# A change to a kernel

A Trainium2 kernel in Tile. Each change is traced through the code before it is run; then its result is given, and at the end why.

## The inputs

From the reference program:

~~~python
D_MODEL = 2048
BATCH = 1
SEQ = 256
DEPTH = 2
PLE_DIM = 256
MIX_WIDTH = D_MODEL
NSA_HEADS = 16
NSA_KV_HEADS = 4
NSA_WIDTH = MIX_WIDTH // 2
NSA_HEAD_DIM = NSA_WIDTH // NSA_HEADS
NSA_KV_WIDTH = NSA_KV_HEADS * NSA_HEAD_DIM
CMP_LEN = 32
CMP_STRIDE = 16
SLC_BLOCK = 64
N_SELECT = 16
WINDOW = 512
Q_BLOCK = 128
LRU_WIDTH = MIX_WIDTH // 4
LRU_BLOCKS = 8
LRU_BLOCK_DIM = LRU_WIDTH // LRU_BLOCKS
CONV_WIDTH = 4
LRU_C = 8.0
GLA_WIDTH = MIX_WIDTH // 4
GLA_HEADS = 4
GLA_HEAD_DIM = GLA_WIDTH // GLA_HEADS
GLA_GATE_RANK = 16
GLA_GATE_TAU = 16.0
GLA_CHUNK = 64
D_FF = 4 * D_MODEL
EPS = 1e-6
NEG_INF = -1e30
IN_SIZES = (NSA_WIDTH, 6 * NSA_KV_WIDTH, 3 * NSA_HEADS,
            LRU_WIDTH, LRU_WIDTH,
            GLA_WIDTH, GLA_WIDTH, GLA_WIDTH, GLA_WIDTH, GLA_GATE_RANK)
D_IN = NSA_WIDTH + 6 * NSA_KV_WIDTH + 3 * NSA_HEADS + 2 * LRU_WIDTH + 4 * GLA_WIDTH + GLA_GATE_RANK
kernel_name = 'hybrid_nsa_rglru_gla_trunk'
~~~

The reference program's inputs, by name, type and shape:

~~~text
x: float32 [1, 256, 2048]
p: float32 [2, 1, 256, 256]
norm_mix_pre: float32 [2, 2048]
w_in: float32 [2, 2048, 5696]
nsa_cmp_w: float32 [2, 2, 2048, 64]
nsa_cmp_pe: float32 [2, 2, 32, 64]
lru_conv_w: float32 [2, 4, 512]
lru_conv_b: float32 [2, 512]
lru_wa: float32 [2, 8, 64, 64]
lru_ba: float32 [2, 512]
lru_wi: float32 [2, 8, 64, 64]
lru_bi: float32 [2, 512]
lru_lambda: float32 [2, 512]
gla_w_gate2: float32 [2, 16, 512]
gla_b_gate: float32 [2, 512]
gla_norm: float32 [2, 512]
w_out: float32 [2, 2048, 2048]
norm_mix_post: float32 [2, 2048]
norm_mlp_pre: float32 [2, 2048]
w_up: float32 [2, 2048, 8192]
w_down: float32 [2, 8192, 2048]
norm_mlp_post: float32 [2, 2048]
w_ple_gate: float32 [2, 2048, 2048]
w_ple: float32 [2, 256, 2048]
~~~

## The kernel

This version passes the check below.

~~~python
import math
from contextlib import ExitStack
import numpy as np
import concourse.bass as bass
import concourse.tile as tile
from concourse import mybir
from concourse._compat import with_exitstack
F32 = mybir.dt.float32
F32R = mybir.dt.float32r
U32 = mybir.dt.uint32
AF = mybir.ActivationFunctionType
ALU = mybir.AluOpType
AX = mybir.AxisListType
PSUM = bass.MemoryType.PSUM
P = 128
D = 2048
T = 256
DIN = 5696
DFF = 8192
NH = 16
PLE = 256
EPS = 1e-6
NEG = -1e30
Q0, KC0, VC0, KS0, VS0, KW0, VW0 = 0, 1024, 1280, 1536, 1792, 2048, 2304
G0, LX0, LY0, GQ0, GK0, GV0, GR0, Z0 = 2560, 2608, 3120, 3632, 4144, 4656, 5168, 5680
NBUF = 8
GRP = 4
NU = 24
NT2 = 9
NRAW = 4
RATE = 1.02
C_D, C_DC, C_SL, C_SLC, C_RV, C_GM, C_SM = 0, 256, 288, 352, 384, 386, 514
C_II = 770
C_ID = C_END = 834
def consts():
    c = np.zeros((P, C_END + P), np.float32)
    p = np.arange(P)
    slope = np.exp2(np.float32(-8.0) * np.arange(1, NH + 1, dtype=np.float32) / np.float32(NH)).astype(np.float32)
    c[:, C_ID:C_ID + P] = np.eye(P)
    c[:, C_II:C_II + 64] = np.concatenate([np.eye(64), np.eye(64)])
    c[:, C_D:C_D + 128] = p[None, :] - p[:, None] - 128
    c[:, C_D + 128:C_D + 256] = np.where(p[None, :] <= p[:, None], p[None, :] - p[:, None], NEG)
    for hf in range(2):
        t = p + 128 * hf
        d = t[:, None] - (16 * np.arange(15)[None, :] + 31)
        c[:, C_DC + 16 * hf:C_DC + 16 * hf + 15] = np.where(d >= 0, -d, NEG)
        c[:, C_DC + 16 * hf + 15] = 2 * NEG
        c[:, C_RV + hf] = (t >= 31)
    for cc in range(2):
        for f in range(4):
            for hf in range(2):
                for x in range(2):
                    sl = slope[8 * cc + 2 * f + x]
                    c[:, C_SL + (cc * 4 + f) * 8 + hf * 4 + x * 2:C_SL + (cc * 4 + f) * 8 + hf * 4 + x * 2 + 2] = sl
                    c[:, C_SLC + cc * 16 + hf * 8 + f * 2 + x] = sl
    c[:, C_GM:C_GM + P] = (p[:, None] <= p[None, :]) & (p[:, None] // 64 == p[None, :] // 64)
    c[:, C_SM:C_SM + 256] = (np.arange(256) % 64 != 0)[None, :]
    return c, slope
class Unit:
    def __init__(self, dmas, gz=None):
        self.dmas, self.gz = dmas, gz
class UT:
    def __init__(self, hi, lo):
        self.hi = [t.rearrange("p (k t) -> p k t", k=4) for t in hi]
        self.lo = [t.rearrange("p (k t) -> p k t", k=4) for t in lo]
    def get(self, kt, t0=0, t1=T):
        return self.hi[kt // 4][:, kt % 4, t0:t1], self.lo[kt // 4][:, kt % 4, t0:t1]
class UW:
    def __init__(self, units):
        self.raw = units
        self.u = [t.rearrange("p (k x t) -> p k x t", k=2, x=2) for t in units]
    def get(self, kt, t0=0, t1=T):
        u = self.u[kt // 2][:, kt % 2]
        return u[:, 0, t0:t1], u[:, 1, t0:t1]
    def both(self, kt):
        return self.raw[kt // 2][:, (kt % 2) * 512:(kt % 2) * 512 + 512]
class Trunk:
    def __init__(self, ctx, tc, a, depth, dbg=None):
        self.tc, self.nc, self.a, self.depth, self.dbg = tc, tc.nc, a, depth, dbg
        self.n = 0
        pool = lambda name, **k: ctx.enter_context(tc.tile_pool(name=name, bufs=1, **k))
        self.sb = pool("sb")
        self.ps = pool("ps", space=PSUM)
        self.cst()
        self.stream = []
        self.loaded = []
        self.bg = []
        self.nrm = [None, None]
        self.par = []
        self.credit = 0.0
    def nm(self, s):
        self.n += 1
        return f"{s}{self.n}"
    def st(self, shape, tag, bufs, dt=F32):
        return self.sb.tile(shape, dt, tag=tag, bufs=bufs, name=self.nm(tag))
    def unit(self, dt=F32):
        return self.st([P, 1024], "u", NU, dt)
    def t2(self, dt=F32):
        return self.st([P, 512], "t2", NT2, dt)
    def sm(self, w=8):
        return self.st([P, w], f"sm{w}", 16 if w <= 8 else 8)
    def acc(self):
        return self.ps.tile([P, 512], F32, tag="acc", bufs=4, name=self.nm("acc"))
    def sc(self):
        return self.ps.tile([P, 512], F32, tag="sc", bufs=2, name=self.nm("sc"))
    def tr(self):
        return self.ps.tile([P, 512], F32, tag="tr", bufs=2, name=self.nm("tr"))
    def dma(self, dst, src):
        self.nc.sync.dma_start(dst, src)
    def split(self, hi, lo, src):
        self.nc.scalar.copy(hi, src)
        self.nc.vector.tensor_sub(lo, src, hi.bitcast(F32))
    def tt(self, out, a, b, op=ALU.mult):
        self.nc.vector.tensor_tensor(out, a, b, op=op)
    def stt(self, out, a, s, b, op0=ALU.mult, op1=ALU.add):
        self.nc.vector.scalar_tensor_tensor(out, a, s, b, op0=op0, op1=op1)
    def ts(self, out, a, s1, s2=None, op0=ALU.mult, op1=ALU.add):
        if s2 is None:
            self.nc.vector.tensor_scalar(out, a, s1, None, op0=op0)
        else:
            self.nc.vector.tensor_scalar(out, a, s1, s2, op0=op0, op1=op1)
    def actf(self, out, a, f, **k):
        self.nc.scalar.activation(out, a, f, **k)
    def mm(self, out, l, r, start, stop):
        self.nc.tensor.matmul(out, l, r, start=start, stop=stop, skip_group_check=True)
    def cst(self):
        nc = self.nc
        self.c = self.sb.tile([P, C_END], F32, name="cst")
        self.id_ = self.sb.tile([P, P], F32, name="ident")
        self.dma(self.id_, self.a["cst"][:, C_ID:C_ID + P])
        self.ident = self.id_
        for _ in range(2):
            self.mm(self.sc(), self.id_, self.id_[:, None, :].to_broadcast([P, 4, P]), True, True)
        self.mhalf = self.sb.tile([P, 8], F32, name="mhalf")
        nc.gpsimd.memset(self.mhalf, -0.5)
    def cst2(self):
        nc, c = self.nc, self.c
        self.dma(c, self.a["cst"][:, 0:C_END])
        self.vc = self.sb.tile([P, 4, 2, 64], F32, name="vcmp")
        nc.gpsimd.memset(self.vc, 0.0)
    def ensure(self, i):
        nc = self.nc
        while len(self.loaded) <= min(i, len(self.stream) - 1):
            u = self.stream[len(self.loaded)]
            raw = self.st([P, 1024], "raw", NRAW)
            hi = self.st([P, 1024], "hi", NBUF, F32R)
            lo = self.st([P, 1024], "lo", NBUF, F32R)
            for dst, src in u.dmas:
                self.dma(dst(raw), src)
            if u.gz is None:
                self.split(hi, lo, raw)
            else:
                hv, lv = (x[:, 0:640].rearrange("p (k n) -> p k n", k=2) for x in (hi, lo))
                if u.gz[1] == 0:
                    self.gz = self.unit()
                    gzr = self.gz.rearrange("p (k n) -> p k n", k=16)
                    for o, c, n in ((0, Z0, 16), (16, G0, 48)):
                        self.dma(gzr[:, :, o:o + n],
                                 self.a["w_in"][u.gz[0]][:, c:c + n].rearrange("(k p) n -> p k n", p=P))
                gz = self.gz[:, u.gz[1] * 128:u.gz[1] * 128 + 128].rearrange("p (k n) -> p k n", k=2)
                self.split(hv[:, :, 0:256], lv[:, :, 0:256], raw[:, 0:512].rearrange("p (k n) -> p k n", k=2))
                self.split(hv[:, :, 256:320], lv[:, :, 256:320], gz)
            self.loaded.append((hi, lo))
    def pump(self, us):
        self.credit = min(self.credit + us * RATE, 4.0)
        while self.credit > 0 and self.bg:
            g = self.bg[0]
            try:
                self.credit -= next(g)
                if len(self.bg) > 1 and g in self.par:
                    self.bg.append(self.bg.pop(0))
            except StopIteration:
                self.bg.pop(0)
        if not self.bg:
            self.credit = 0.0
    def drain(self, gen):
        while gen in self.bg:
            try:
                next(self.bg[0])
            except StopIteration:
                self.bg.pop(0)
    def form_a(self, base, nu, k0, ut, evac, grp=1, kpu=2, w=512, ring=None):
        accs = [(ring or self.acc)() for _ in range(2)]
        self.ensure(base)
        for g in range(0, nu, grp):
            us = range(g, min(nu, g + grp))
            for hf in range(2):
                for u in us:
                    self.ensure(base + u)
                    hi, lo = self.loaded[base + u]
                    for k in range(kpu):
                        kt = k0 + kpu * u + k
                        uh, ul = ut.get(kt, hf * 128, hf * 128 + 128)
                        wh, wl = hi[:, k * w:k * w + w], lo[:, k * w:k * w + w]
                        last = u == nu - 1 and k == kpu - 1
                        o = accs[hf][:, 0:w]
                        self.mm(o, uh, wh, u == 0 and k == 0, False)
                        self.mm(o, uh, wl, False, False)
                        self.mm(o, ul, wh, False, last)
                    if hf:
                        self.ensure(base + u + NBUF)
                    self.pump(0.72 * kpu * w / 1024)
                if g + grp >= nu:
                    evac(hf, accs[hf])
    def banks(self, which):
        if which == "acc":
            return [self.acc() for _ in range(4)]
        return [self.sc(), self.sc(), self.tr(), self.tr()]
    def form_b(self, base, nu, ut, evac, w=256, which=None, dst=None):
        nf, kpu = w // 128, 1024 // w
        accs = [self.acc() for _ in range(nf)] if which is None else self.banks(which)
        self.ensure(base)
        for u in range(nu):
            self.ensure(base + u)
            hi, lo = self.loaded[base + u]
            for x in range(2):
                for f in range(nf):
                    o = accs[f]
                    for k in range(kpu):
                        kt = kpu * u + k
                        sl = slice(k * w + f * 128, k * w + f * 128 + 128)
                        last = u == nu - 1 and k == kpu - 1
                        if x == 0:
                            self.mm(o, hi[:, sl], ut.both(kt), u == 0 and k == 0, False)
                        else:
                            self.mm(o[:, 0:T], lo[:, sl], ut.get(kt)[0], False, last)
            self.ensure(base + u + NBUF)
            self.pump(1.4)
        for b in range(nf // 2):
            t = self.t2() if dst is None else dst
            for f in range(2):
                o, s = accs[2 * b + f], t[:, f * 256:f * 256 + 256]
                self.nc.scalar.copy(s, o[:, T:2 * T])
                self.tt(s, o[:, 0:T], s, ALU.add)
            if evac:
                evac(b, t)
    def var(self, ss, out, eps=EPS):
        s = self.sm()
        self.nc.vector.reduce_sum(s[:, 0:1], ss, axis=AX.X)
        self.ts(out, s[:, 0:1], 1.0 / D, eps)
    def rstd(self, ss, eps=EPS, keep=None):
        s = self.sm() if keep is None else keep
        self.var(ss, s[:, 0:1], eps)
        self.nc.gpsimd.tensor_tensor(s[:, 1:2], s[:, 0:1], self.mhalf[:, 0:1], op=ALU.pow)
        return s[:, 1:2]
    def sumsq(self, src, dst):
        j = self.t2()
        self.actf(j, src, AF.Square, accum_out=dst)
    def to_t(self, src, n, hf, ut):
        b = self.tr()
        for k in range(4):
            self.nc.tensor.transpose(b[:, k * 128:k * 128 + 128], src[:, k * 128:k * 128 + 128], self.ident)
        bv = b.rearrange("p (k t) -> p k t", k=4)
        sl = slice(hf * 128, hf * 128 + 128)
        for x in range(2):
            u = ut.u[2 * n + x]
            self.split(u[:, :, 0, sl], u[:, :, 1, sl], bv[:, 2 * x:2 * x + 2])
    def new_ut(self, n=8):
        return UW([self.unit(F32R) for _ in range(n)])
    def gain(self, name, i):
        g = [self.unit(), self.unit()]
        for k in range(2):
            self.dma(g[k], self.a[name][i, k * 1024:k * 1024 + 1024].partition_broadcast(P))
        return g
    @staticmethod
    def col(units, n):
        return units[n // 2][:, (n % 2) * 512:(n % 2) * 512 + 512]
    def pre_norm(self, hf, hg, ss, ut):
        self.nrm[hf] = self.st([P, 4], "nrm", 4)
        r = self.rstd(ss, keep=self.nrm[hf])
        for n in range(4):
            c = self.col(hg, n)
            self.ts(c, c, r)
            self.to_t(c, n, hf, ut)
    def plan(self):
        a = self.a
        s = self.stream
        self.base = {}
        def add(key, units):
            self.base[key] = len(s)
            s.extend(units)
        def std(w, r0, c0, n=8):
            return [Unit([(lambda x: x.rearrange("p (k n) -> p k n", k=2),
                           w[r0 + u * 256:r0 + u * 256 + 256, c0:c0 + 512].rearrange("(k p) n -> p k n", p=P))])
                    for u in range(n)]
        def narrow(w, c0):
            return [Unit([(lambda x: x.rearrange("p (k n) -> p k n", k=4),
                           w[u * 512:u * 512 + 512, c0:c0 + 256].rearrange("(k p) n -> p k n", p=P))])
                    for u in range(4)]
        for i in range(self.depth):
            w = a["w_in"][i]
            def cols(u, kpu, tot, o, c, n):
                return (lambda x: x[:, 0:kpu * tot].rearrange("p (k n) -> p k n", k=kpu)[:, :, o:o + n],
                        w[u * kpu * P:(u + 1) * kpu * P, c:c + n].rearrange("(k p) n -> p k n", p=P))
            add((i, "vw"), [Unit([cols(u, 4, 256, 0, VW0, 256)]) for u in range(4)])
            add((i, "vs"), [Unit([cols(u, 2, 256, 0, VS0, 256)], (i, u)) for u in range(8)])
            for b, c in enumerate((KC0, VC0)):
                add((i, "c", b), narrow(w, c))
            for b, c in enumerate((KS0, KW0)):
                add((i, "k", b), narrow(w, c))
            for c in range(4):
                add((i, "q", c), narrow(w, 256 * c))
            for key, c in (("gv", GV0), ("gr", GR0)):
                add((i, key), std(w, 0, c))
            for key, c in (("gk", GK0), ("gq", GQ0), ("lx", LX0), ("ly", LY0)):
                for b in range(2):
                    add((i, key, b), narrow(w, c + 256 * b))
            w = a["w_out"][i]
            for n in range(4):
                add((i, "o1", n), std(w, 0, n * 512, 4))
            for n in range(4):
                add((i, "o2", n), std(w, 1024, n * 512, 4))
            for n in range(2):
                add((i, "pl", n), std(a["w_ple"][i], 0, n * 512, 1))
            for r in range(4):
                for c in range(4):
                    add((i, "up", r, c), std(a["w_up"][i], 0, (r * 4 + c) * 512))
                for n in range(4):
                    add((i, "dn", r, n), std(a["w_down"][i], r * 2048, n * 512))
            for n in range(2, 4):
                add((i, "pl", n), std(a["w_ple"][i], 0, n * 512, 1))
            for n in range(4):
                add((i, "pg", n), std(a["w_ple_gate"][i], 0, n * 512))
    def load_params(self, i):
        a = self.a
        rows = self.st([P, P], "rows", 1)
        self.dma(rows[0:16], a["lru_conv_w"][i].rearrange("k (c p) -> (k c) p", p=P))
        for k, nme in enumerate(("lru_conv_b", "lru_ba", "lru_bi", "lru_lambda", "gla_b_gate")):
            self.dma(rows[16 + 4 * k:20 + 4 * k], a[nme][i].rearrange("(c p) -> c p", p=P))
        pe = a["nsa_cmp_pe"][i].rearrange("v (lp l) d -> (v lp) l d", l=2)
        self.dma(rows[36:68].rearrange("p (l d) -> p l d", l=2), pe)
        for l in range(2):
            self.dma(rows[68:100, 64 - l * 64:128 - l * 64], pe[:, l])
        return rows
    def params(self, rows):
        b = self.tr()
        self.nc.tensor.transpose(b[:, 0:100], rows[0:100], self.ident[0:100, 0:100])
        pc = self.st([P, 100], "pc", 2)
        self.nc.vector.tensor_copy(pc, b[:, 0:100])
        self.pc = pc
        self.cw = lambda k, c: pc[:, 4 * k + c:4 * k + c + 1]
        self.pe = lambda kv, sw: pc[:, 36 + 16 * kv + 32 * sw:52 + 16 * kv + 32 * sw]
        lam = pc[:, 28:32]
        w = self.st([P, 40], "lam", 2)
        ab, e, num, d, w2, acc, sp4 = (w[:, 4 * k:4 * k + 4] for k in range(7))
        hb = w[:, 28:36]
        self.actf(ab, lam, AF.Abs)
        self.actf(e, ab, AF.Exp, scale=-1.0)
        self.ts(d, e, 2.0, op0=ALU.add)
        self.nc.vector.reciprocal(d, d)
        self.tt(num, e, d)
        self.tt(w2, num, num)
        self.ts(acc, w2, 1.0 / 17)
        for m in (15, 13, 11, 9, 7, 5, 3):
            self.stt(acc, acc, 1.0 / m, w2, op0=ALU.add, op1=ALU.mult)
        self.stt(acc, acc, 1.0, num, op0=ALU.add, op1=ALU.mult)
        self.ts(ab, lam, -1.0, 0.0, op0=ALU.mult, op1=ALU.max)
        self.stt(sp4, acc, 2.0, ab, op0=ALU.mult, op1=ALU.add)
        self.ts(sp4, sp4, 4.0)
        self.ts(num, sp4, -1.0)
        self.ts(hb, pc[:, 20:28], 0.5)
        self.sp4, self.nsp4, self.hba, self.hbi = sp4, num, hb[:, 0:4], hb[:, 4:8]
    def layer(self, i, ut):
        nc, a = self.nc, self.a
        B = lambda *k: self.base[(i,) + k]
        wk = [self.unit(), self.unit()]
        for kv in range(2):
            self.dma(wk[kv].rearrange("p (l n) -> p l n", l=16),
                     a["nsa_cmp_w"][i, kv].rearrange("(l p) n -> p l n", p=P))
        v = self.unit().rearrange("p (h b n) -> p h b n", h=2, b=2)
        self.form_a(B("vw"), 4, 0, ut, lambda hf, acc: nc.scalar.copy(v[:, hf, 1], acc[:, 0:256]), 2, 4, 256)
        gt = self.st([P, 2, 48], "gt", 1)
        z = self.sm(32)
        def ev_vs(hf, acc):
            nc.scalar.copy(v[:, hf, 0], acc[:, 0:256])
            nc.vector.tensor_copy(z[:, hf * 16:hf * 16 + 16], acc[:, 256:272])
            self.actf(gt[:, hf], acc[:, 272:320], AF.Tanh, scale=0.5)
        rows = self.load_params(i)
        self.form_a(B("vs"), 8, 0, ut, ev_vs, 1, 2, 320)
        self.ts(gt, gt, 0.5, 0.5)
        gtv = self.st([P, 2, 16], "gtv", 1)
        self.tt(gtv, gt.rearrange("p h (n b) -> p h n b", b=3)[:, :, :, 0],
                self.c[:, C_RV:C_RV + 2, None].to_broadcast([P, 2, 16]))
        self.gt, self.gtv = gt, gtv
        gzt = self.st([16, T], "gzt", 1)
        b = self.tr()
        for hf in range(2):
            nc.tensor.transpose(b[0:16, hf * 128:hf * 128 + 128], z[:, hf * 16:hf * 16 + 16], self.ident)
        nc.scalar.copy(gzt, b[0:16, 0:T])
        kcu = self.unit()
        kc = kcu.rearrange("p (s c t) -> p s c t", s=2, c=2)
        for x in range(2):
            self.form_b(B("c", x), 4, ut, None, dst=kcu[:, x * 512:x * 512 + 512])
        self.params(rows)
        cm = {}
        self.bg.append(self.compress(kc, wk, cm))
        kh, kl = [], []
        for _ in range(2):
            t = self.unit(F32R)
            kh.append(t.rearrange("p (g b t) -> p g b t", g=2, b=2))
            t = self.unit(F32R)
            nc.gpsimd.memset(t.bitcast(F32)[64:128], 0.0)
            kl.append(t.rearrange("p (g b t) -> p g b t", g=2, b=2))
        def ev_k(b, acc):
            for c in range(2):
                for gp in range(2):
                    sl, so = slice(gp * 64, gp * 64 + 64), slice(64 - gp * 64, 128 - gp * 64)
                    pv = acc[sl, c * 256:c * 256 + 256]
                    nc.scalar.copy(kh[c][sl, gp, b], pv)
                    nc.vector.tensor_sub(kl[c][0:64, gp, b], pv, kh[c][sl, gp, b].bitcast(F32))
                    nc.scalar.copy(kh[c][so, gp, b], pv)
        for x in range(2):
            self.form_b(B("k", x), 4, ut, lambda b, t: ev_k(x, t))
        if self.dbg:
            for c in range(2):
                self.dbg("kh", [kh[c].rearrange("p g b t -> p (g b t)"), kl[c].rearrange("p g b t -> p (g b t)")])
        nhi = [self.unit(F32R) for _ in range(2)]
        nlo = [self.unit(F32R) for _ in range(2)]
        nsa = []
        for c in range(2):
            qa = [self.unit(F32R).rearrange("p (j t) -> p j t", j=4) for _ in range(2)]
            def ev_q(b, acc):
                for f in range(2):
                    for x in range(2):
                        j = 2 * f + x
                        s = float(np.float32(0.125) / self.slope[8 * c + 4 * b + j])
                        sl = slice(x * 64, x * 64 + 64)
                        pv = acc[sl, f * 256:f * 256 + 256]
                        nc.scalar.activation(qa[b][sl, j], pv, AF.Copy, scale=s)
                        if x:
                            nc.scalar.activation(qa[b][0:64, j], pv, AF.Copy, scale=s)
                        self.stt(qa[b][64:128, j], pv, s, qa[b][sl, j].bitcast(F32), op0=ALU.mult, op1=ALU.subtract)
            for x in range(2):
                self.form_b(B("q", 2 * c + x), 4, ut, lambda b, t: ev_q(x, t))
            if self.dbg:
                self.dbg("qa", [x.rearrange("p j t -> p (j t)") for x in qa])
            g = self.nsa(c, qa, kh, kl, v, cm, nhi[c], nlo[c])
            nsa.append(g)
            self.bg.append(g)
        gv = self.unit().rearrange("p (h n) -> p h n", h=2)
        self.form_a(B("gv"), 8, 0, ut, lambda hf, acc: nc.scalar.copy(gv[:, hf], acc))
        gg = self.unit().rearrange("p (h n) -> p h n", h=2)
        def ev_r(hf, acc):
            t = self.t2()
            self.actf(t, acc, AF.Tanh, scale=0.5)
            self.stt(gg[:, hf], t, 1.0, acc, op0=ALU.add, op1=ALU.mult)
        self.form_a(B("gr"), 8, 0, ut, ev_r)
        kt_, qt_ = self.unit(), self.unit()
        def proj(key, dst):
            for x in range(2):
                self.form_b(B(key, x), 4, ut, None, dst=dst[:, x * 512:x * 512 + 512])
        proj("gk", kt_)
        proj("gq", qt_)
        gl = []
        g_gla = self.gla(i, gzt, kt_, qt_, gv, gg, gl)
        self.bg.append(g_gla)
        xt = self.unit()
        proj("lx", xt)
        yt = self.unit()
        ll = []
        g_lru = self.lru(i, xt, yt, ll)
        self.bg.append(g_lru)
        self.par += [g_gla, g_lru]
        proj("ly", yt)
        for g in nsa:
            self.drain(g)
        mix = UT(nhi, nlo)
        pt = [self.t2(F32R).rearrange("p (k t) -> p k t", k=2) for _ in range(2)]
        for hf in range(2):
            praw = self.t2()[:, 0:256]
            self.dma(praw, a["p"][i, 0, hf * 128:hf * 128 + 128])
            b = self.tr()
            for k in range(2):
                nc.tensor.transpose(b[:, k * 128:k * 128 + 128], praw[:, k * 128:k * 128 + 128], self.ident)
            sl = slice(hf * 128, hf * 128 + 128)
            self.split(pt[0][:, :, sl], pt[1][:, :, sl], b[:, 0:256].rearrange("p (k t) -> p k t", k=2))
        class PT:
            def get(s, kt, t0, t1):
                return pt[0][:, kt, t0:t1], pt[1][:, kt, t0:t1]
        gpost = self.gain("norm_mix_post", i)
        y = [[self.unit(), self.unit()] for _ in range(2)]
        for n in range(4):
            self.form_a(B("o1", n), 4, 0, mix, lambda hf, acc: nc.scalar.copy(self.col(y[hf], n), acc))
        self.drain(g_gla)
        self.drain(g_lru)
        (ghi, glo), (lhi, llo) = gl, ll
        mix = UT(nhi + [lhi, ghi], nlo + [llo, glo])
        if self.dbg:
            self.dbg("mixhi", [nhi[0], nhi[1], lhi, ghi])
            self.dbg("mixlo", [nlo[0], nlo[1], llo, glo])
        gpre = self.gain("norm_mlp_pre", i)
        ss = [self.sm(4) for _ in range(2)]
        u2 = self.new_ut()
        def post(hf, n, acc, gpost, y, ss):
            yc = self.col(y[hf], n)
            self.tt(yc, acc, yc, ALU.add)
            self.sumsq(yc, ss[hf][:, n:n + 1])
            self.tt(yc, yc, self.col(gpost, n))
        epsc = [self.st([P, 1], "epsc", 2) for _ in range(2)]
        def ev_o2(hf, acc):
            with self.tc.high_priority():
                post(hf, n, acc, gpost, y, ss)
                if n == 3:
                    r = self.rstd(ss[hf])
                    nr = self.nrm[hf]
                    for m in range(4):
                        h = self.h[hf][m]
                        self.stt(h, self.col(y[hf], m), r, h)
                        t = self.t2()
                        self.stt(t, h, nr[:, 1:2], self.col(gpre, m), op0=ALU.mult, op1=ALU.mult)
                        self.to_t(t, m, hf, u2)
        def finish_norm():
            for hf in range(2):
                s2, v = self.sm(4), self.sm()
                for m in range(4):
                    self.sumsq(self.h[hf][m], s2[:, m:m + 1])
                self.var(s2, v[:, 0:1])
                nc.vector.reciprocal(v[:, 1:2], self.nrm[hf][:, 0:1])
                self.tt(v[:, 2:3], v[:, 0:1], v[:, 1:2])
                self.stt(epsc[hf], v[:, 2:3], EPS, v[:, 2:3], op0=ALU.mult, op1=ALU.mult)
        for n in range(4):
            self.form_a(B("o2", n), 4, 8, mix, ev_o2, GRP if n == 3 else 1)
        if self.dbg:
            self.dbg("h1", [self.h[hf][n] for hf in range(2) for n in range(4)])
        pp = [[self.unit(), self.unit()] for _ in range(2)]
        def ple(n):
            def ev(hf, acc):
                with self.tc.high_priority():
                    nc.scalar.mul(self.col(pp[hf], n), acc, 0.5)
            self.form_a(B("pl", n), 1, 0, PT(), ev)
        ple(0)
        ple(1)
        y = [[self.unit(), self.unit()] for _ in range(2)]
        ss = [self.sm(4) for _ in range(2)]
        for r in range(4):
            hid = self.new_ut()
            for c in range(4):
                def ev_up(b, t):
                    self.stt(t, t, 0.0, t, op0=ALU.max, op1=ALU.mult)
                    u = hid.u[2 * c + b]
                    self.split(u[:, :, 0], u[:, :, 1], t.rearrange("p (k t) -> p k t", k=2))
                if r == 0 and c == 0:
                    def ev_up0(hf, acc):
                        rl, sq = self.t2(), self.t2()
                        self.actf(rl, acc, AF.Relu)
                        self.tt(sq, rl, rl)
                        self.to_t(sq, 0, hf, hid)
                    self.form_a(B("up", r, c), 8, 0, u2, ev_up0, GRP)
                else:
                    self.form_b(B("up", r, c), 8, u2, ev_up, 512, "sc" if (r > 0) == (c % 2 == 0) else "acc")
            if r == 0:
                finish_norm()
            if r == 3:
                gpost = self.gain("norm_mlp_post", i)
                u3 = self.new_ut()
            for n in range(4):
                def ev_dn(hf, acc):
                    yc = self.col(y[hf], n)
                    if r == 0:
                        nc.scalar.copy(yc, acc)
                    elif r < 3:
                        self.tt(yc, acc, yc, ALU.add)
                    else:
                        with self.tc.high_priority():
                            post(hf, n, acc, gpost, y, ss)
                            if n == 3:
                                rs = self.rstd(ss[hf], epsc[hf])
                                for m in range(4):
                                    h = self.h[hf][m]
                                    self.stt(h, self.col(y[hf], m), rs, h)
                                    self.to_t(h, m, hf, u3)
                self.form_a(B("dn", r, n), 8, 0, hid, ev_dn, GRP if r == 3 and n == 3 else 1,
                            ring=(self.sc, self.tr)[n] if r > 0 and n < 2 else self.acc)
        ple(2)
        ple(3)
        if self.dbg:
            self.dbg("h2", [self.h[hf][n] for hf in range(2) for n in range(4)])
        last = i == self.depth - 1
        ss = [self.sm(4) for _ in range(2)]
        if not last:
            gpre = self.gain("norm_mix_pre", i + 1)
            hg = [[self.unit(), self.unit()] for _ in range(2)]
            u4 = self.new_ut()
        def ev_pg(hf, acc):
            t = self.t2()
            h = self.h[hf][n]
            pc = self.col(pp[hf], n)
            with self.tc.high_priority():
                w = 256 if last and n == 3 and hf else 512
                for c in range(0, 512, w):
                    sl = slice(c, c + w)
                    self.actf(t[:, sl], acc[:, sl], AF.Tanh, scale=0.5)
                    self.stt(t[:, sl], t[:, sl], 1.0, pc[:, sl], op0=ALU.add, op1=ALU.mult)
                    self.tt(h[:, sl], h[:, sl], t[:, sl], ALU.add)
                    if last:
                        self.dma(self.a["out"][0, hf * 128:hf * 128 + 128, n * 512 + c:n * 512 + c + w], h[:, sl])
                if not last:
                    self.sumsq(h, ss[hf][:, n:n + 1])
                    self.tt(self.col(hg[hf], n), h, self.col(gpre, n))
                    if n == 3:
                        self.pre_norm(hf, hg[hf], ss[hf], u4)
        for n in range(4):
            self.form_a(B("pg", n), 8, 0, u3, ev_pg, GRP if n in (0, 3) else 1)
        return None if last else u4
    def compress(self, kc, wk, cm):
        nc = self.nc
        blkk = self.unit()
        nc.gpsimd.memset(blkk, 0.0)
        bk = blkk.rearrange("p (l g c n) -> p l g c n", l=16, g=2, c=2)
        bv = []
        for y in range(2):
            t = self.unit()
            nc.gpsimd.memset(t, 0.0)
            bv.append(t.rearrange("p (l c g n) -> p l c g n", l=8, c=2, g=2))
        for l in range(2):
            for gp in range(2):
                sl, sg = slice(l * 64, l * 64 + 64), slice(gp * 64, gp * 64 + 64)
                for kv in range(2):
                    pe = self.pe(kv, l ^ gp)[sg].rearrange("p (y x) -> p y x", y=2)
                    src = kc[sg, kv].rearrange("p c (m x l) -> p l x c m", x=8, l=2)[:, l]
                    for y in range(2):
                        pb = pe[:, y, :, None, None].to_broadcast([64, 8, 2, 15])
                        if kv == 0:
                            self.tt(bk[sl, y * 8:y * 8 + 8, gp, :, 0:15], src[:, :, :, y:y + 15], pb, ALU.add)
                        else:
                            self.tt(bv[y][sl, :, :, gp, 0:15], src[:, :, :, y:y + 15], pb, ALU.add)
                yield 1.3
        wkv = [w.rearrange("p (l n) -> p l n", l=16) for w in wk]
        b = self.tr()
        for lp in range(16):
            for gp in range(2):
                self.mm(b[gp * 64:gp * 64 + 64, 0:32], wkv[0][:, lp], bk[:, lp, gp].rearrange("p c n -> p (c n)"),
                        lp == 0, lp == 15)
            if lp % 4 == 3:
                yield 0.8
        kc2 = self.st([P, 2, 2, 2, 16], "kc2", 1, F32R)
        nc.gpsimd.memset(kc2.bitcast(F32), 0.0)
        for gp in range(2):
            sl, so = slice(gp * 64, gp * 64 + 64), slice(64 - gp * 64, 128 - gp * 64)
            pv = b[sl, 0:32].rearrange("p (c n) -> p c n", c=2)
            nc.scalar.copy(kc2[sl, :, gp, 0], pv)
            nc.vector.tensor_sub(kc2[0:64, :, gp, 1], pv, kc2[sl, :, gp, 0].bitcast(F32))
            nc.scalar.copy(kc2[so, :, gp, 0], pv)
        b = self.tr()
        for lp in range(16):
            x = lp % 2
            self.mm(b[x * 64:x * 64 + 64, 0:128], wkv[1][:, lp], bv[lp // 8][:, lp % 8].rearrange("p c g n -> p (c g n)"),
                    lp < 2, lp >= 14)
            if lp % 4 == 3:
                yield 0.8
        vt = self.t2()[:, 0:128]
        nc.scalar.copy(vt, b[:, 0:128])
        b = self.tr()
        self.mm(b[:, 0:64], vt, self.c[:, C_II:C_II + 64], True, True)
        for g in range(4):
            for x in range(2):
                nc.scalar.copy(self.vc[x * 32:x * 32 + 32, g, x], b[g * 32:g * 32 + 32, 0:64])
        cm["k"] = kc2
        yield 0.8
    def seed(self, S, d, n):
        self.nc.scalar.copy(S.rearrange("p (x k) -> p x k", x=n), d[:, None, :].to_broadcast([P, n, 512 // n]))
    def nsa(self, c, qa, kh, kl, v, cm, mhi, mlo):
        nc = self.nc
        qs = lambda j, hf: qa[j // 4][:, j % 4, hf * 128:hf * 128 + 128]
        S = self.sc()
        Sv = S.rearrange("p (h j x n) -> p h j x n", h=2, j=8, x=2)
        for hf in range(2):
            for j in range(8):
                o = S[:, (hf * 8 + j) * 32:(hf * 8 + j) * 32 + 32]
                self.mm(o, qs(j, hf), cm["k"][:, c, j // 4].rearrange("p x n -> p (x n)"), hf == 0 and j == 0, True)
        dc = self.c[:, C_DC:C_DC + 32].rearrange("p (h n) -> p h n", h=2)
        t = self.t2()[:, 0:256].rearrange("p (h j n) -> p h j n", h=2, j=8)
        for hf in range(2):
            self.tt(t[:, hf], Sv[:, hf, :, 0], dc[:, hf, None, :].to_broadcast([P, 8, 16]), ALU.add)
        t = t.rearrange("p h j n -> p (h j) n")
        Sx = S.rearrange("p (g x n) -> p g x n", g=16, x=2)
        self.tt(t, t, Sx[:, :, 1], ALU.add)
        Sg = t
        mx = self.sm(16)
        nc.vector.tensor_reduce(mx, Sg, axis=AX.X, op=ALU.max, negate=True)
        pc = self.t2().rearrange("p (x n) -> p x n", n=32)
        nc.gpsimd.memset(pc, 0.0)
        self.tt(t, Sg, mx[:, :, None].to_broadcast([P, 16, 16]), ALU.add)
        self.tt(t, t, self.c[:, C_SLC + c * 16:C_SLC + c * 16 + 16, None].to_broadcast([P, 16, 16]))
        pcv = pc[:, :, 0:16]
        self.actf(pcv, t, AF.Exp)
        yield 1.2
        den = self.sm(16)
        nc.vector.reduce_sum(den, pcv, axis=AX.X)
        nc.vector.reciprocal(den, den)
        self.tt(den.rearrange("p (h j) -> p h j", h=2), den.rearrange("p (h j) -> p h j", h=2),
                self.gtv[:, :, 8 * c:8 * c + 8])
        self.tt(pcv, pcv, den[:, :, None].to_broadcast([P, 16, 16]))
        pct = self.unit()
        nc.gpsimd.memset(pct[64:128], 0.0)
        pctv = pct.rearrange("p (j t) -> p j t", j=4)
        for jj in range(2):
            b = self.tr()
            for x in range(2):
                for hf in range(2):
                    j = 2 * jj + x
                    nc.tensor.transpose(b[0:64, (2 * x + hf) * 128:(2 * x + hf) * 128 + 128],
                                        pc[:, hf * 8 + 2 * j:hf * 8 + 2 * j + 2].rearrange("p g n -> p (g n)"), self.ident)
            nc.scalar.copy(pct[0:64, jj * 512:jj * 512 + 512], b[0:64, :])
        yield 1.5
        for j in range(4):
            mx, nb, den = self.sm(), self.sm(), self.sm()
            sl8 = self.c[:, C_SL + (c * 4 + j) * 8:C_SL + (c * 4 + j) * 8 + 8]
            pts = []
            gp = j // 2
            for st in range(3):
                S = self.sc()
                if st == 0:
                    self.seed(S, self.c[:, C_D + 128:C_D + 256], 4)
                    for x in range(2):
                        o = S[:, x * 256:x * 256 + 256]
                        self.mm(o, qs(2 * j + x, 0), kh[c][:, gp, :, 0:128], False, False)
                        self.mm(o, qs(2 * j + x, 0), kl[c][:, gp, :, 0:128], False, True)
                    m0, mw = 0, 4
                else:
                    self.seed(S, self.c[:, C_D:C_D + 256], 2)
                    x = st - 1
                    self.mm(S, qs(2 * j + x, 1), kh[c][:, gp].rearrange("p b k -> p (b k)"), False, False)
                    self.mm(S, qs(2 * j + x, 1), kl[c][:, gp].rearrange("p b k -> p (b k)"), False, True)
                    m0, mw = 4 + 2 * x, 2
                nc.vector.tensor_reduce(mx[:, m0:m0 + mw], S.rearrange("p (x k) -> p x k", x=mw), axis=AX.X, op=ALU.max,
                                        negate=True)
                self.tt(nb[:, m0:m0 + mw], mx[:, m0:m0 + mw], sl8[:, m0:m0 + mw])
                pe = self.t2()
                kk = 512 // mw
                for x in range(mw):
                    h = 8 * c + 2 * j + (x // 2 if st == 0 else st - 1)
                    self.actf(pe[:, x * kk:x * kk + kk], S[:, x * kk:x * kk + kk], AF.Exp,
                              bias=nb[:, m0 + x:m0 + x + 1], scale=float(self.slope[h]),
                              accum_out=den[:, m0 + x:m0 + x + 1])
                pts.append((pe, m0, mw, kk))
                yield 1.1
            cf = self.sm()
            nc.vector.reciprocal(cf, den)
            gv = self.gt.rearrange("p h (c j g b) -> p h c j g b", c=2, g=2, j=4)[:, :, c, j, :, 1:3]
            self.tt(cf.rearrange("p (h g b) -> p h g b", h=2, g=2), cf.rearrange("p (h g b) -> p h g b", h=2, g=2), gv)
            for pe, m0, mw, kk in pts:
                for x in range(mw):
                    self.ts(pe[:, x * kk:x * kk + kk], pe[:, x * kk:x * kk + kk], cf[:, m0 + x:m0 + x + 1])
            yield 1.4
            PT = [self.unit()[:, 0:768].rearrange("p (b k) -> p b k", b=2) for _ in range(2)]
            for st, (pe, m0, mw, kk) in enumerate(pts):
                b = self.tr()
                for x in range(4):
                    nc.tensor.transpose(b[:, x * 128:x * 128 + 128], pe[:, x * 128:x * 128 + 128], self.ident)
                if st == 0:
                    for x in range(2):
                        nc.scalar.copy(PT[x][:, :, 0:128], b[:, x * 256:x * 256 + 256].rearrange("p (b k) -> p b k", b=2))
                elif st == 1:
                    nc.scalar.copy(PT[0][:, :, 128:384], b.rearrange("p (b k) -> p b k", b=2))
                else:
                    nc.vector.tensor_copy(PT[1][:, :, 128:384], b.rearrange("p (b k) -> p b k", b=2))
            yield 1.2
            o = self.tr()[:, 0:T]
            g = 2 * c + gp
            for x in range(2):
                self.mm(o[x * 64:x * 64 + 64], self.vc[:, g, x], pctv[:, j], True, False)
            for br in range(2):
                for kb in range(2):
                    for x in range(2):
                        self.mm(o[x * 64:x * 64 + 64, kb * 128:T], v[:, kb, br, g * 64:g * 64 + 64],
                                PT[x][:, br, (256 if kb else 0):(384 if kb else 256)], False, br == 1 and kb == 1)
            self.split(mhi[:, j * 256:j * 256 + 256], mlo[:, j * 256:j * 256 + 256], o)
            yield 0.5
    def gla_gate(self, gzt, wg2, e1, e2):
        nc = self.nc
        ab, mn = self.unit(), self.unit()
        for b in range(2):
            px = self.sc()
            for x in range(2):
                h = 2 * b + x
                pv = px[:, x * 256:x * 256 + 256]
                self.mm(pv, wg2[:, h * 128:h * 128 + 128], gzt[0:16, :], x == 0, True)
            for x in range(2):
                h = 2 * b + x
                pv = px[:, x * 256:x * 256 + 256]
                bc = self.pc[:, 32 + h:33 + h]
                self.actf(ab[:, h * 256:h * 256 + 256], pv, AF.Abs, bias=bc)
                self.ts(mn[:, h * 256:h * 256 + 256], pv, bc, 0.0, op0=ALU.add, op1=ALU.min)
            yield 1.0
        self.actf(ab, ab, AF.Exp, scale=-1.0)
        self.actf(ab, ab, AF.Ln, bias=1.0)
        self.tt(mn, mn, ab, ALU.subtract)
        yield 2.5
        for h in range(4):
            sl = slice(h * 256, h * 256 + 256)
            nc.vector.tensor_tensor_scan(ab[:, sl], self.c[:, C_SM:C_SM + 256], mn[:, sl], 0.0, op0=ALU.mult, op1=ALU.add)
        self.actf(e1, ab, AF.Exp, scale=1.0 / 16)
        self.actf(e2, ab, AF.Exp, scale=-1.0 / 16)
        yield 1.4
    def gla(self, i, gzt, kt, qt, gv, gg, gl):
        nc = self.nc
        small = self.unit()
        wg2, ng = small[0:16, 0:512], small[:, 512:1024]
        self.dma(wg2, self.a["gla_w_gate2"][i])
        self.dma(ng, self.a["gla_norm"][i].partition_broadcast(P))
        e1, e2 = self.unit(), self.unit()
        yield from self.gla_gate(gzt, wg2, e1, e2)
        self.tt(kt, kt, e2)
        yield 1.1
        self.stt(qt, qt, 128.0 ** -0.5, e1, op0=ALU.mult, op1=ALU.mult)
        yield 1.1
        for hf in range(2):
            self.tt(gg[:, hf], gg[:, hf], ng)
        yield 1.1
        ev = e1.rearrange("p (h n t) -> p h n t", h=4, n=4)
        ke = self.unit()
        self.tt(ke.rearrange("p (x t) -> p x t", t=64), kt.rearrange("p (x t) -> p x t", t=64),
                e1.rearrange("p (x t) -> p x t", t=64)[:, :, 63:64].to_broadcast([P, 16, 64]))
        yield 2.5
        ket = self.unit().rearrange("p (h n) -> p h n", h=2)
        for hf in range(2):
            b = self.tr()
            for h in range(4):
                nc.tensor.transpose(b[:, h * 128:h * 128 + 128], ke[:, h * 256 + hf * 128:h * 256 + hf * 128 + 128], self.ident)
            nc.scalar.copy(ket[:, hf], b)
        yield 1.0
        Ss = [None]
        for n in range(3):
            b = self.sc()
            sl = slice((n % 2) * 64, (n % 2) * 64 + 64)
            for h in range(4):
                hs = slice(h * 128, h * 128 + 128)
                self.mm(b[:, hs], ket[sl, n // 2, hs], gv[sl, n // 2, hs], h == 0, True)
            s = self.t2()
            if n == 0:
                nc.scalar.copy(s, b)
            else:
                for h in range(4):
                    hs = slice(h * 128, h * 128 + 128)
                    self.stt(s[:, hs], Ss[-1][:, hs], ev[:, h, n, 63:64], b[:, hs])
            Ss.append(s)
            yield 0.8
        ss = self.sm(8)
        ghi, glo = self.unit(F32R), self.unit(F32R)
        gl += [ghi, glo]
        ov = []
        for hf in range(2):
            b = self.sc()
            am = self.t2()
            nc.gpsimd.memset(am, 0.0)
            for h in range(4):
                sl = slice(h * 256 + hf * 128, h * 256 + hf * 128 + 128)
                self.mm(b[:, h * 128:h * 128 + 128], kt[:, sl], qt[:, sl], h == 0, True)
            nc.vector.copy_predicated(am.rearrange("p (h t) -> p h t", h=4),
                                      self.c[:, C_GM:C_GM + P].bitcast(U32)[:, None, :].to_broadcast([P, 4, P]),
                                      b.rearrange("p (h t) -> p h t", h=4))
            o = self.tr()
            for h in range(4):
                hs = slice(h * 128, h * 128 + 128)
                self.mm(o[:, hs], am[:, hs], gv[:, hf, hs], h == 0, False)
                for x in range(2):
                    n = 2 * hf + x
                    if n:
                        self.mm(o[x * 64:x * 64 + 64, hs], qt[:, h * 256 + n * 64:h * 256 + n * 64 + 64], Ss[n][:, hs],
                                False, True)
            yield 1.0
            os_ = self.t2()
            nc.scalar.copy(os_, o)
            j = self.t2()
            self.actf(j, os_, AF.Square)
            nc.vector.reduce_sum(ss[:, hf * 4:hf * 4 + 4], j.rearrange("p (h n) -> p h n", h=4), axis=AX.X)
            ov.append(os_)
            yield 1.0
        self.ts(ss, ss, 1.0 / 128, EPS)
        nc.gpsimd.tensor_tensor(ss, ss, self.mhalf, op=ALU.pow)
        self.ts(ss, ss, 0.5)
        yield 2.5
        for hf in range(2):
            o = ov[hf].rearrange("p (h n) -> p h n", h=4)
            self.tt(o, o, ss[:, hf * 4:hf * 4 + 4, None].to_broadcast([P, 4, P]))
            self.tt(ov[hf], ov[hf], gg[:, hf])
            yield 1.5
            b = self.tr()
            for h in range(4):
                nc.tensor.transpose(b[:, h * 128:h * 128 + 128], ov[hf][:, h * 128:h * 128 + 128], self.ident)
            sl = slice(hf * 128, hf * 128 + 128)
            self.split(ghi.rearrange("p (h t) -> p h t", h=4)[:, :, sl], glo.rearrange("p (h t) -> p h t", h=4)[:, :, sl],
                       b.rearrange("p (h t) -> p h t", h=4))
            yield 1.8
    def lru(self, i, xt, yt, ll):
        nc = self.nc
        wb = self.unit()
        nc.gpsimd.memset(wb, 0.0)
        wbd = []
        for g, nme in enumerate(("lru_wa", "lru_wi")):
            t = wb[:, g * 512:g * 512 + 512].rearrange("p (c n) -> p c n", c=4)
            for x in range(2):
                self.dma(t[x * 64:x * 64 + 64, :, x * 64:x * 64 + 64],
                         self.a[nme][i].rearrange("(c x) p n -> x p c n", x=2)[x])
            wbd.append(t)
        xc = self.unit()
        c4 = lambda t, c: t[:, c * 256:c * 256 + 256]
        for c in range(4):
            o = c4(xc, c)
            x = c4(xt, c)
            self.ts(o, x, self.cw(3, c), self.pc[:, 16 + c:17 + c])
            for k in range(3):
                self.stt(o[:, 3 - k:T], x[:, 0:T - 3 + k], self.cw(k, c), o[:, 3 - k:T])
            yield 1.3
        ti, aa, tz = (self.unit() for _ in range(3))
        tr_ = self.unit()
        for g, (dst, hb) in enumerate(((tr_, self.hba), (ti, self.hbi))):
            for b in range(2):
                px = self.sc()
                for x in range(2):
                    c = 2 * b + x
                    self.mm(px[:, x * 256:x * 256 + 256], wbd[g][:, c], c4(xc, c), x == 0, True)
                for x in range(2):
                    c = 2 * b + x
                    self.actf(c4(dst, c), px[:, x * 256:x * 256 + 256], AF.Tanh, bias=hb[:, c:c + 1], scale=0.5)
                yield 0.8
        for c in range(4):
            s, ns = self.sp4[:, c:c + 1], self.nsp4[:, c:c + 1]
            self.actf(c4(aa, c), c4(tr_, c), AF.Exp, bias=ns, scale=ns)
            self.actf(c4(tz, c), c4(tr_, c), AF.Tanh, bias=s, scale=s)
            yield 0.8
        self.tt(tr_, aa, aa)
        yield 1.1
        self.stt(tz, tr_, 1.0, tz, op0=ALU.add, op1=ALU.mult)
        yield 1.1
        self.actf(tz, tz, AF.Sqrt, scale=0.25)
        self.stt(ti, ti, 1.0, xc, op0=ALU.add, op1=ALU.mult)
        yield 1.1
        self.tt(ti, ti, tz)
        yield 1.1
        for c in range(4):
            nc.vector.tensor_tensor_scan(c4(xc, c), c4(aa, c), c4(ti, c), 0.0, op0=ALU.mult, op1=ALU.add)
            if c % 2:
                yield 0.7
        self.actf(tz, yt, AF.Square)
        self.ts(tz, tz, 0.044715, 1.0)
        self.tt(tz, tz, yt)
        yield 1.5
        self.actf(tz, tz, AF.Tanh, scale=math.sqrt(2.0 / math.pi))
        self.stt(tz, tz, 1.0, yt, op0=ALU.add, op1=ALU.mult)
        yield 1.1
        self.stt(xc, xc, 0.5, tz, op0=ALU.mult, op1=ALU.mult)
        yield 1.1
        lhi, llo = self.unit(F32R), self.unit(F32R)
        ll += [lhi, llo]
        self.split(lhi, llo, xc)
        yield 1.1
    def run(self):
        self.plan()
        a = self.a
        self.h = [[self.sb.tile([P, 512], F32, name=f"h{hf}{n}") for n in range(4)] for hf in range(2)]
        ut = self.new_ut()
        for hf in range(2):
            for n in range(4):
                self.dma(self.h[hf][n], a["x"][0, hf * 128:hf * 128 + 128, n * 512:n * 512 + 512])
            if hf == 0:
                gpre = self.gain("norm_mix_pre", 0)
                self.ensure(1)
            ss = self.sm(4)
            with self.tc.high_priority():
                for n in range(4):
                    self.sumsq(self.h[hf][n], ss[:, n:n + 1])
                self.nrm[hf] = self.st([P, 4], "nrm", 4)
                r = self.rstd(ss, keep=self.nrm[hf])
                for n in range(4):
                    t = self.t2()
                    self.actf(t, self.h[hf][n], AF.Copy, scale=r)
                    self.tt(t, t, self.col(gpre, n))
                    self.to_t(t, n, hf, ut)
        self.cst2()
        for i in range(self.depth):
            ut = self.layer(i, ut)
@with_exitstack
def trunk(ctx, tc, args, depth=2, dbg=None):
    k = Trunk.__new__(Trunk)
    k.slope = consts()[1]
    k.__init__(ctx, tc, args, depth, dbg)
    k.run()
_INS = ['x', 'p', 'norm_mix_pre', 'w_in', 'nsa_cmp_w', 'nsa_cmp_pe', 'lru_conv_w', 'lru_conv_b', 'lru_wa', 'lru_ba',
        'lru_wi', 'lru_bi', 'lru_lambda', 'gla_w_gate2', 'gla_b_gate', 'gla_norm', 'w_out', 'norm_mix_post',
        'norm_mlp_pre', 'w_up', 'w_down', 'norm_mlp_post', 'w_ple_gate', 'w_ple']
def kernel(**inputs):
    import concourse.bacc as _bacc
    from concourse.bass_utils import run_bass_kernel_spmd as _run
    nc = _bacc.Bacc("TRN2", target_bir_lowering=False, num_devices=1, dynamic_dma_scratch_size=1024)
    arrays, args = {}, {}
    for name in _INS:
        arrays[f"in_{name}_dram"] = np.ascontiguousarray(inputs[name])
    arrays["in_cst_dram"] = consts()[0]
    for name in _INS + ["cst"]:
        a = arrays[f"in_{name}_dram"]
        args[name] = nc.dram_tensor(f"in_{name}_dram", a.shape, mybir.dt.from_np(a.dtype), kind="ExternalInput").ap()
    args["out"] = nc.dram_tensor("out_0_dram", (1, T, D), F32, kind="ExternalOutput").ap()
    with tile.TileContext(nc) as tc:
        trunk(tc, args)
    r = _run(nc, [arrays], core_ids=[0])
    return r.results[0]["out_0_dram"]
~~~

## The check

Each version is built for the chip and then run in the instruction-level simulator with its race detector on. The run must end, and the outputs must be finite and agree with the reference within bounds. A version can fail by a data race, a semaphore race, a deadlock, NaN or inf, wrong values, a read of memory that it has not written, or a refusal by the build. The simulator fills memory that was never written with NaN and refuses most reads of bytes that still belong to an earlier tile. Tile gives a tile its slot at its first write; tiles of one tag take their slots in the order in which the code first writes them, while other ready work may be reordered; a deadlock over slots is found when the kernel is built. The race detector takes semaphore waits and drains, with what follows from them, as order. Queue order serves between TensorE's matmuls and transposes, except in the row-tile case below; on another engine it does not order a compute instruction's write after an earlier compute instruction's read, whatever the distance. It also counts as data races, when nothing orders them, two engines on one PSUM bank and 32-partition quadrant, reads included; two matmuls from different row tiles of one tiling mode into one bank and quadrant; and two Pool instructions in which different Q7 cores both read or both write the same 16 partitions, the cores being counted from each operand's start partition. A wait on an engine's compute instruction covers its earlier compute instructions. Most reads of SBUF or PSUM bytes last written under another tensor's name are refused, padding included.

## Change 1, to the kernel above

~~~diff
--- before.py
+++ after.py
@@ -368,7 +368,7 @@
             self.dma(wk[kv].rearrange("p (l n) -> p l n", l=16),
                      a["nsa_cmp_w"][i, kv].rearrange("(l p) n -> p l n", p=P))
         v = self.unit().rearrange("p (h b n) -> p h b n", h=2, b=2)
-        self.form_a(B("vw"), 4, 0, ut, lambda hf, acc: nc.scalar.copy(v[:, hf, 1], acc[:, 0:256]), 2, 4, 256)
+        self.form_a(B("vw"), 4, 0, ut, lambda hf, acc: nc.scalar.copy(v[:, hf, 1], acc[:, 0:256]), 4, 4, 256)
         gt = self.st([P, 2, 48], "gt", 1)
         z = self.sm(32)
         def ev_vs(hf, acc):
@@ -399,7 +399,6 @@
             t = self.unit(F32R)
             kh.append(t.rearrange("p (g b t) -> p g b t", g=2, b=2))
             t = self.unit(F32R)
-            nc.gpsimd.memset(t.bitcast(F32)[64:128], 0.0)
             kl.append(t.rearrange("p (g b t) -> p g b t", g=2, b=2))
         def ev_k(b, acc):
             for c in range(2):
@@ -409,6 +408,7 @@
                     nc.scalar.copy(kh[c][sl, gp, b], pv)
                     nc.vector.tensor_sub(kl[c][0:64, gp, b], pv, kh[c][sl, gp, b].bitcast(F32))
                     nc.scalar.copy(kh[c][so, gp, b], pv)
+                nc.scalar.copy(kl[c][64:128, :, b], kl[c][0:64, :, b].bitcast(F32))
         for x in range(2):
             self.form_b(B("k", x), 4, ut, lambda b, t: ev_k(x, t))
         if self.dbg:
@@ -527,7 +527,7 @@
             def ev(hf, acc):
                 with self.tc.high_priority():
                     nc.scalar.mul(self.col(pp[hf], n), acc, 0.5)
-            self.form_a(B("pl", n), 1, 0, PT(), ev)
+            self.form_a(B("pl", n), 1, 0, PT(), ev, ring=self.acc if n % 2 else self.sc)
         ple(0)
         ple(1)
         y = [[self.unit(), self.unit()] for _ in range(2)]
@@ -605,12 +605,12 @@
     def compress(self, kc, wk, cm):
         nc = self.nc
         blkk = self.unit()
-        nc.gpsimd.memset(blkk, 0.0)
         bk = blkk.rearrange("p (l g c n) -> p l g c n", l=16, g=2, c=2)
+        nc.gpsimd.memset(blkk.rearrange("p (x n) -> p x n", n=16)[:, :, 15:16], 0.0)
         bv = []
         for y in range(2):
             t = self.unit()
-            nc.gpsimd.memset(t, 0.0)
+            nc.gpsimd.memset(t[:, 0:512].rearrange("p (x n) -> p x n", n=16)[:, :, 15:16], 0.0)
             bv.append(t.rearrange("p (l c g n) -> p l c g n", l=8, c=2, g=2))
         for l in range(2):
             for gp in range(2):
~~~

### Trace

1. Hunks in order.
   - Hunk 1: `form_a` for "vw" goes from grp 2 to grp 4. It touches weight rings `hi`/`lo`/`raw`, two `acc` banks and the first write of `v`.
   - Hunk 2: the Pool memset of `kl` partitions 64:128 is removed.
   - Hunk 3: `ev_k` gains a ScalarE copy from `kl[c][0:64, :, b]` to `kl[c][64:128, :, b]`.
   - Hunk 4: `ple` takes its banks from `sc` for even n and from `acc` for odd n.
   - Hunk 5: in `compress`, the full memsets of `blkk` and of the two `bv` units become memsets of single columns in 16-wide groups. For `bv` only columns 0:512 are covered.

2. Hunk 1: can grp 4 exhaust the 8 `hi`/`lo` slots? There are 4 units, so g=0 only. With hf=0, `self.ensure(base + u)` needs units 0..3. With hf=1, u=0 calls `ensure(8)`, whose ninth `hi` tile wants unit 0's slot. The last readers of unit 0 are the hf=1, u=0 matmuls, already written above that call. At u=3, `ensure(11)` wants unit 3's slot, likewise just read. The evac for hf=0 now comes before hf=1 starts, so `v` may take its `u` slot before `self.gz` does in layer 0. Live units then are ut 8, gpre 2, wk 2, v and gz, 14 of 24. The order is satisfiable.

3. Hunks 2 and 3: is all of `kl` written before the nsa matmuls read it? The view is p g b t. For each c, gp=0,1 write `kl[c][0:64, gp, b]`, b being x=0 and then x=1. The added copy sits after the gp loop, so both g rows exist, and it writes partitions 64:128 for g=0,1 and that b. After x=1 all 128 partitions by 1024 columns are written. The source is VectorE output and the copy is on ScalarE; these are tracked tile accesses, so a wait falls between them. The shift from partition 0 to 64 has the same form as `nc.scalar.copy(kh[c][so, gp, b], pv)`, both operands starting at quadrant boundaries in SBUF.

4. Does the value still hold? `qa` carries q_hi in 0:64 and q_lo in 64:128. `kh` holds k_hi in both halves, giving (q_hi+q_lo)·k_hi. The `kl` product was q_hi·k_lo and now also has q_lo·k_lo, the missing term of the exact product. The result moves nearer the fp32 value.

5. Without the memset, `kl` gets its slot at the first `tensor_sub`, behind the units of `compress`. Live `u` tiles there: ut 8, wk 2, v 1, kcu 1, blkk and bv 3, kh 2, kl 2, in all 19 of 24. No cycle arises.

6. Hunk 4: n=0 takes two `sc` tiles (bufs=2), n=1 two `acc`, n=2 `sc`, n=3 `acc`. Both `sc` slots have earlier readers from generators already drained, or from "up"/"dn" evacs already written for n=2. The group starts with start=True over 512 columns, and by the Trainium skill's PSUM page that clears the bits of the whole bank in the written quadrants. The reader is the tracked `nc.scalar.mul`. Nothing stays open.

7. Hunk 5, `blkk`: the layout is (l=16, g=2, c=2, n), so n = 1024/64 = 16. The adds write `bk[sl, y * 8:y * 8 + 8, gp, :, 0:15]` for l=0,1 (both partition halves), gp=0,1 and y=0,1. That fills n=0..14 of all 64 groups. The memset view has x=64 groups and writes column 15 of each, so every byte read by `bk[:, lp, gp]` is written.

8. Hunk 5, `bv`: is n also 16 here? The view is `"p (l c g n) -> p l c g n", l=8, c=2, g=2`, so n = 1024/32 = 32. The adds write `bv[y][sl, :, :, gp, 0:15]`, columns 0..14 of each 32-wide group. The new memset on `t[:, 0:512]` writes offsets 15, 31, 47, ..., 511. In group 0, columns 0..14, 15 and 31 are written; columns 16..30 are not. In group 16 (offset 512, l=4) only 512..526 are written; 527..543 have no writer.

9. Are those columns read? The second matmul loop takes `bv[lp // 8][:, lp % 8].rearrange("p c g n -> p (c g n)")`, 2·2·32 = 128 columns, into `b[..., 0:128]`. At lp=0 it streams columns 0..127 of `bv[0]`, among them 16..30, never written under this tile. At lp=4 it streams 512..639, with 527..543 unwritten. The last trip, lp=15, reads 896..1023 of `bv[1]` with the same gaps. No other line writes them; the removed `nc.gpsimd.memset(t, 0.0)` was their only source.

10. What follows depends on the slot: a reused `u` slot still holds an earlier tile's bytes, and the read is refused; a fresh slot gives NaN. NaN would pass through `vt` into `self.vc` rows 16..30 of a block, and 0 times NaN in the `pctv` matmul would keep it. Either way the first wrong event is the matmul's read of unwritten columns.

11. Weighing: hunks 1 to 4 and the `blkk` part close. The `bv` gap is hit on every schedule in layer 0's `compress` at lp=0. The forecast is a failure by a read of memory never written, with NaN as the lesser alternative label.

Verdict before the run: it reads memory that it has not written, or goes out of bounds (chance of passing: 2 in 100).

### Result

The version read memory that it had not written, or went out of bounds.

~~~text
RuntimeError: Attempt to read data for sbuf tensor u159_837 (id: 154) accessed memory that's partially uninitialized
~~~

## Trying a fix

Steps 8 and 9 found it. Counting the `nm` calls makes `u159` the first `bv` tile, after `blkk` at 158; suffix 837 and id 154 are only labels. The repair must zero columns 15..31 of all 32 groups, across all 1024 columns.

~~~diff
--- before.py
+++ after.py
@@ -611,5 +611,5 @@
         for y in range(2):
             t = self.unit()
-            nc.gpsimd.memset(t[:, 0:512].rearrange("p (x n) -> p x n", n=16)[:, :, 15:16], 0.0)
+            nc.gpsimd.memset(t.rearrange("p (x n) -> p x n", n=32)[:, :, 15:32], 0.0)
             bv.append(t.rearrange("p (l c g n) -> p l c g n", l=8, c=2, g=2))
         for l in range(2):
~~~

The adds write columns 0..14 of each 32-wide group and the memset writes 15..31: 32 groups times 32 columns is all 1024, on all 128 partitions. The columns from 15 are zero, as `self.vc` needs. No tile or slot is added, and the Pool memset starts at partition 0. The remaining risk is a fault hidden behind this stop, in the `kl` copy or the `ple` banks, though both trace clean. Chance of passing: 93 in 100.

The patched version passed the check.

The pass confirms that the bytes missing from the `bv` units were the fault that stopped the run. The patch cures it: 17 memset columns and 15 added ones fill each 32-wide group. It gives up only part of the reduction of the `bv` memset; the other hunks stay, though no run tested any of them alone. No further place needs mending, and the patched version was not run on a chip. The try's "as `self.vc` needs" is too strict: the columns from 15 meet zero weights, so they must be written and finite, and zero is the simple choice.

## Why change 1 failed

The rule comes from the check text and the message: most reads that include unwritten bytes are refused, this matmul's among them, whatever their values would do later. Before the change, the full `nc.gpsimd.memset(t, 0.0)` protected these lines, since it did not depend on the group width of the view.

A chip would not stop at the read (not run). The stray values reach rows 15..31 of each `self.vc` block, where the compressed weights are zero: columns 16..31 of `pc` are memset, and column 15 is masked with `2 * NEG`. Finite leftovers would cancel, while leftover NaN or inf bits would not. The code does not settle which bytes lie there.

The trace in hindsight. The forecast was right. Steps 8 and 9 decided it, and their gaps, 16..30 and 527..543, recount correctly. Step 10 is false in "into `self.vc` rows 16..30 of a block": the matmuls accumulate over lp, and lp 4 to 7 and 12 to 15 also lack column 15 and column 31, so the rows are 15..31. Its open choice between a refused read and NaN is settled: the read itself was refused as partially uninitialized. The patched version passes with the other hunks untouched, which supports the closings of steps 2 to 7 under the simulator only.

To carry over. When a full memset shrinks to padding columns only, work out the group width of each tile's own view and check that memset and writers together cover every column the matmul reads; a sibling tile's width, here 16 against 32, does not carry over.
